# A change to a kernel

A Trainium2 kernel in Tile. Each change is traced through the code before it is run; then its result is given, and at the end why.

## The inputs

From the reference program:

~~~python
D_MODEL = 1024
BATCH = 1
SEQ = 256
DEPTH = 2
N_EVEN = (DEPTH + 1) // 2
N_ODD = DEPTH // 2
D_FF = 2816
RMS_EPS = 1e-6
MIX_WIDTH = D_MODEL
GMLP_WIDTH = MIX_WIDTH // 2
GMLP_GROUPS = 4
GMLP_GROUP_DIM = GMLP_WIDTH // GMLP_GROUPS
GMLP_CHUNK = 128
MOBA_WIDTH = MIX_WIDTH - GMLP_WIDTH
MOBA_HEAD_DIM = 128
MOBA_HEADS = MOBA_WIDTH // MOBA_HEAD_DIM
MOBA_BLOCK = 256
MOBA_TOPK = 3
MOBA_Q_CHUNK = 64
ROPE_THETA = 500000.0
ROT_DIM = MOBA_HEAD_DIM // 4
HYB_IN_WIDTH = 2 * GMLP_WIDTH + 3 * MOBA_WIDTH
CONV_WIDTH = 3
CONV_DIM = D_MODEL
NEG_INF = -1e30
kernel_name = 'hybrid_gmlp_moba_shortconv_macaron'
_drawn_inputs = setup_inputs
def setup_inputs(seed: int = 0) -> dict:
    key = jax.random.key(seed)
    ks = jax.random.split(key, 16)
    def nrm(k, shape, fan_in):
        return jax.random.normal(k, shape, jnp.float32) * (fan_in ** -0.5)
    def gain(k, shape):
        return 1.0 + 0.02 * jax.random.normal(k, shape, jnp.float32)
    return {
        'x': jax.random.normal(ks[0], (BATCH, SEQ, D_MODEL), jnp.float32),
        'positions': jnp.broadcast_to(jnp.arange(SEQ, dtype=jnp.int32)[None, :], (BATCH, SEQ)),
        'ffn_norm': gain(ks[1], (DEPTH, 2, D_MODEL)),
        'ffn_w_gate': nrm(ks[2], (DEPTH, 2, D_MODEL, D_FF), D_MODEL),
        'ffn_w_up': nrm(ks[3], (DEPTH, 2, D_MODEL, D_FF), D_MODEL),
        'ffn_w_down': nrm(ks[4], (DEPTH, 2, D_FF, D_MODEL), D_FF),
        'mix_norm': gain(ks[5], (DEPTH, D_MODEL)),
        'hyb_w_in': nrm(ks[6], (N_EVEN, D_MODEL, HYB_IN_WIDTH), D_MODEL),
        'gmlp_v_norm': gain(ks[7], (N_EVEN, GMLP_WIDTH)),
        'gmlp_w_s': nrm(ks[8], (N_EVEN, GMLP_GROUPS, GMLP_CHUNK, GMLP_CHUNK), GMLP_CHUNK),
        'gmlp_b_s': 1.0 + 0.1 * jax.random.normal(ks[9], (N_EVEN, GMLP_GROUPS, GMLP_CHUNK), jnp.float32),
        'hyb_w_out': nrm(ks[10], (N_EVEN, MIX_WIDTH, D_MODEL), MIX_WIDTH),
        'conv_w_in': nrm(ks[11], (N_ODD, D_MODEL, 3 * CONV_DIM), D_MODEL),
        'conv_w': nrm(ks[12], (N_ODD, CONV_WIDTH, CONV_DIM), CONV_WIDTH),
        'conv_w_out': nrm(ks[13], (N_ODD, CONV_DIM, D_MODEL), CONV_DIM),
        'final_norm': gain(ks[14], (D_MODEL,)),
    }
def setup_inputs(seed=0):
    import zlib
    import numpy as np
    out = dict(_drawn_inputs(seed))
    spreads = {}
    factors = {'ffn_norm': 2.903, 'gmlp_v_norm': 24.603, 'final_norm': 8.257, 'gmlp_b_s': 3.157}
    for name, (base, spread) in spreads.items():
        noise = np.random.default_rng([zlib.crc32(name.encode()), seed]).standard_normal(out[name].shape)
        drawn = base * np.exp(spread * noise) if base else spread * noise
        out[name] = jnp.asarray(drawn.astype(out[name].dtype))
    for name, factor in factors.items():
        out[name] = (out[name] * factor).astype(out[name].dtype)
    return out
~~~

## The kernel

This version passes the check below. Parts that the changes do not touch are left out, as marked.

~~~python
import math
from contextlib import ExitStack
import numpy as np
import concourse.bass as bass
import concourse.tile as tile
from concourse import mybir
from concourse._compat import with_exitstack
F32 = mybir.dt.float32
FR = mybir.dt.float32r
I32 = mybir.dt.int32
AF = mybir.ActivationFunctionType
ALU = mybir.AluOpType
AX = mybir.AxisListType
PSUM = bass.MemoryType.PSUM
P = 128
S = 256
NT = S // P
D = 1024
KB = D // P
FF = 2816
FB = FF // P
EPS = 1e-6
H = 4
HD = 128
HALF = 16
NEG = -1e30
RAW_BUFS = 5
HI_BUFS = 4
LO_BUFS = 4
AHEAD = 3
ORDER = "nnsnsnsnssnsnsnsnsnssnsssn"
class Item:
    def __init__(self, loads, split, sums=(), drop=None):
        self.loads, self.sums, self.split = loads, sums, split
        self.drop = [split] if drop is None else drop
class Weights:
    def __init__(self, nc, pool, items):
        self.nc, self.pool, self.items = nc, pool, items
        self.src = [load for item in items for load in item.loads]
        self.loaded = self.summed = self.highs = self.lows = self.used = 0
        self.raw, self.parts, self.queue = {}, {}, []
        self.free = [f"raw{i}" for i in range(RAW_BUFS)]
    def load_piece(self, i, s, e):
        name, src = self.src[i]
        if name not in self.raw:
            tag = self.free.pop(0)
            self.raw[name] = self.pool.tile(list(src.shape), F32, tag=tag, bufs=1, name="raw"), tag
            self.loaded = i + 1
        self.nc.sync.dma_start(self.raw[name][0][:, s:e], src[:, s:e])
    def load(self):
        while self.loaded < len(self.src) and self.free:
            self.load_piece(self.loaded, 0, self.src[self.loaded][1].shape[1])
    def tile(self, i):
        return self.raw[self.items[i].split][0]
    def part(self, i, tag):
        parts = self.parts.setdefault(i, {})
        if tag not in parts:
            parts[tag] = self.pool.tile(list(self.tile(i).shape), FR, tag=tag,
                                        bufs=HI_BUFS if tag == "whi" else LO_BUFS, name=f"{tag}{i}")
        return parts[tag]
    def sums(self, n):
        while self.summed < min(len(self.items), n):
            for dst, x, y, op in self.items[self.summed].sums:
                self.nc.vector.tensor_tensor(self.raw[dst][0], self.raw[x][0], self.raw[y][0], op=op)
            self.summed += 1
    def high(self, i, s, e):
        self.nc.scalar.activation(self.part(i, "whi")[:, s:e], self.tile(i)[:, s:e], AF.Copy)
        self.highs = i + 1
    def low(self, i, s, e):
        hi, lo, raw = self.part(i, "whi"), self.part(i, "wlo"), self.tile(i)
        self.nc.vector.tensor_tensor(lo[:, s:e], raw[:, s:e], hi[:, s:e].bitcast(F32), op=ALU.subtract)
        self.lows = i + 1
        if e == raw.shape[1]:
            for name in self.items[i].drop:
                self.free.append(self.raw.pop(name)[1])
            self.load()
    def afterwards(self, fn):
        self.queue.append(fn)
    def catch_up(self):
        n = min(len(self.items), self.used + AHEAD)
        while self.highs < n:
            self.sums(self.highs + 1)
            self.high(self.highs, 0, self.tile(self.highs).shape[1])
        self.flush(min(len(self.items), self.used + AHEAD - 1))
        self.sums(self.used + AHEAD + 1)
    def flush(self, n=None):
        while self.lows < (self.highs if n is None else n):
            self.low(self.lows, 0, self.tile(self.lows).shape[1])
        queue, self.queue = self.queue, []
        for fn in queue:
            fn()
    def next(self, later=False):
        i = self.used
        self.used += 1
        if not later:
            self.catch_up()
        parts = self.parts.pop(i)
        return parts["whi"], parts["wlo"]
@with_exitstack
def block_kernel(ctx: ExitStack, tc: tile.TileContext, a, out):
    nc = tc.nc
    const = ctx.enter_context(tc.tile_pool(name="const", bufs=1))
    wpool = ctx.enter_context(tc.tile_pool(name="w", bufs=1))
    act = ctx.enter_context(tc.tile_pool(name="act", bufs=1))
    psum = ctx.enter_context(tc.tile_pool(name="psum", bufs=1, space=PSUM))
    ctx.enter_context(tc.manual_schedule())
    turns = {"ps": 0, "m": 0}
    def ps(i=None):
        if i is None:
            i = turns["ps"] = (turns["ps"] + 1) % 3
        return psum.tile([P, 2, 512], F32, tag=f"ps{i}", bufs=1, name="ps")
    def misc(i=None):
        if i is None:
            i = turns["m"] = (turns["m"] + 1) % 2
        return psum.tile([P, 512], F32, tag=f"m{i}", bufs=1, name="misc")
    def cols(w):
        return w.rearrange("(kb p) c -> p kb c", p=P)
    names = iter(range(1 << 20))
    def chunk(src):
        name = next(names)
        return Item([(name, src)], name)
    def plain_unit(g, u, c):
        for k in range(0, KB, 4):
            for w in (g, u):
                yield chunk(w[:, k:k + 4, c])
    def sum_unit(g, u, c):
        b11, b12, b21, b22 = (next(names) for _ in range(4))
        lo, hi = slice(0, 4), slice(4, 8)
        yield Item([(b11, u[:, lo, c])], b11, drop=[])
        yield Item([(b12, g[:, lo, c])], b11, [(b11, b11, b12, ALU.subtract)], drop=[])
        yield Item([(b22, g[:, hi, c])], b11, [(b11, b11, b22, ALU.subtract)], drop=[])
        yield Item([], b22, drop=[])
        yield Item([], b12, [(b12, b12, b22, ALU.add)], drop=[b12, b22])
        yield Item([(b21, u[:, hi, c])], b21, drop=[])
        yield Item([], b11, [(b11, b11, b21, ALU.add)], drop=[b11, b21])
    def unit_cols(j):
        return slice(256 + j * 512, 256 + (j + 1) * 512)
    def ffn_items(l, s, natural):
        g, u, d = (cols(a[n][l, s]) for n in ("ffn_w_gate", "ffn_w_up", "ffn_w_down"))
        yield chunk(g[:, :, :256])
        yield chunk(u[:, :, :256])
        plain = (i for j in (0, 2, 4) for i in plain_unit(g, u, unit_cols(j)))
        sums = (i for j in (1, 3) for i in sum_unit(g, u, unit_cols(j)))
        for c in ORDER:
            yield next(plain if c == "n" else sums)
        if natural:
            for c in range(2):
                for f in range(0, FB, 4):
                    yield chunk(d[:, f:min(f + 4, FB), c * 512:(c + 1) * 512])
        else:
            for dp in range(KB // 2):
                for f in range(0, FB, 8):
                    yield chunk(d[:, f:min(f + 8, FB), dp * 256:(dp + 1) * 256])
    def all_items():
        yield from ffn_items(0, 0, False)
        w = cols(a["hyb_w_in"][0])
        u = 0
        for c in (2, 3, 1, None, 4, None):
            if c is None:
                yield chunk(w[:, :, u * 256:(u + 1) * 256])
                u += 1
            else:
                for k in range(0, KB, 4):
                    yield chunk(w[:, k:k + 4, c * 512:(c + 1) * 512])
        w = cols(a["hyb_w_out"][0])
        for c in range(4):
# ... lines 167 to 177 left out
    W = Weights(nc, wpool, list(all_items()))
    ident = const.tile([P, P], F32, name="ident")
# ... lines 180 to 182 left out
    ones = const.tile([P, P], F32, name="ones")
    nc.vector.memset(ones, 1.0)
    causal = const.tile([P, NT * P], F32, name="causal")
# ... lines 186 to 188 left out
    warm = const.tile([P, 1], F32, name="warm")
    gains = {}
    def gain_rows(dma, sources):
        rows = act.tile([P, P], F32, tag="rows", bufs=2, name="rows")
        nc.vector.memset(rows, 0.0)
        r0 = 0
        for _, v in sources:
            dma.dma_start(rows[r0:r0 + v.shape[0]], v)
            r0 += v.shape[0]
        def columns():
            m = misc(1)
            nc.tensor.transpose(m[:, :P], rows, ident)
            g = const.tile([P, r0], F32, name=f"gains_{sources[0][0]}")
            nc.vector.tensor_copy(g, m[:, :r0])
            c = 0
            for name, v in sources:
                gains[name] = g[:, c:c + v.shape[0]]
                c += v.shape[0]
        return columns
    def gain(name, i):
        return gains[name][:, i:i + 1]
    def mm_t(dst, w, x, start, stop):
        whi, wlo = w
        nc.tensor.matmul(dst, whi, x, start=start, stop=False, skip_group_check=True)
        nc.tensor.matmul(dst[:, :S], wlo, x[:, :S], start=False, stop=stop, skip_group_check=True)
    def mm_run(dst, ws, xs, start, stop):
        n = len(xs)
        for k in range(0, n, 2):
            for i in (k, k + 1):
                nc.tensor.matmul(dst, ws[i][0], xs[i], start=start and i == 0, stop=False, skip_group_check=True)
            for i in (k, k + 1):
                nc.tensor.matmul(dst[:, :S], ws[i][1], xs[i][:, :S], start=False, stop=stop and i == n - 1,
                                 skip_group_check=True)
    def mm_s(dst, w, x, start, stop):
        whi, wlo = w
        nc.tensor.matmul(dst[:, :S], whi, x[:, :S], start=start, stop=False, skip_group_check=True)
        nc.tensor.matmul(dst[:, :S], whi, x[:, S:], start=False, stop=False, skip_group_check=True)
        nc.tensor.matmul(dst[:, :S], wlo, x[:, :S], start=False, stop=stop, skip_group_check=True)
    def mm_n(dst, x, w, start, stop):
        (whi, wlo), (xhi, xlo) = w, x
        nc.tensor.matmul(dst, xhi, whi, start=start, stop=False, skip_group_check=True)
        nc.tensor.matmul(dst, xhi, wlo, start=False, stop=False, skip_group_check=True)
        nc.tensor.matmul(dst, xlo, whi, start=False, stop=stop, skip_group_check=True)
    def rsqrt(dst, src, scale, bias=EPS):
        n = src.shape[-1]
        def tmp(name, dtype=F32):
            return act.tile([P, n], dtype, tag=f"rs_{name}{n}", bufs=1, name=f"rs_{name}")
        v, h, q, z = tmp("v"), tmp("h", I32), tmp("q"), tmp("z")
        nc.vector.tensor_scalar(v, src, scale, bias, op0=ALU.mult, op1=ALU.add)
# ... lines 238 to 248 left out
    def rsqrt_root(dst, src, scale, bias):
        v, q, y = (act.tile([P, 1], F32, tag=f"rr_{name}", bufs=1, name=f"rr_{name}") for name in "vqy")
        nc.scalar.activation(y, src, AF.Sqrt, scale=scale, bias=bias)
        nc.vector.tensor_scalar(v, src, scale, bias, op0=ALU.mult, op1=ALU.add)
        nc.vector.reciprocal(y, y)
        nc.vector.scalar_tensor_tensor(q, y, -0.5, y, op0=ALU.mult, op1=ALU.mult)
        nc.vector.tensor_tensor(q, q, v, op=ALU.mult)
        nc.vector.scalar_tensor_tensor(dst, q, 1.5, y, op0=ALU.add, op1=ALU.mult)
    def half(t, b):
        return t[:, b * S:(b + 1) * S]
    xT = [const.tile([P, 2 * S], F32, name=f"xT{c}") for c in range(KB // 2)]
    class Norm:
        def __init__(self, gain_of):
            self.gain_of = gain_of
            self.x = [None] * KB
            self.acc = act.tile([P, 2 * S], F32, tag="acc", bufs=1, name="acc")
            self.sums = self.rstd = self.rbc = None
        def parts(self, c, src):
            for b in range(2):
                d = 2 * c + b
                self.x[d] = act.tile([P, 2 * S], FR, tag=f"x{d}", name=f"x{d}")
                nc.scalar.activation(half(self.x[d], 0), half(src, b), AF.Copy, scale=self.gain_of(d))
            for b in range(2):
                d = 2 * c + b
                hi, lo = half(self.x[d], 0), half(self.x[d], 1)
                nc.vector.scalar_tensor_tensor(lo, half(src, b), self.gain_of(d), hi.bitcast(F32),
                                               op0=ALU.mult, op1=ALU.subtract)
        def squares(self, c):
            if c == 0:
                nc.scalar.activation(self.acc, xT[c], AF.Square)
            else:
                sq = act.tile([P, 2 * S], F32, tag="sq", bufs=2, name="sq")
                nc.scalar.activation(sq, xT[c], AF.Square)
                nc.vector.tensor_tensor(self.acc, self.acc, sq, op=ALU.add)
            if c == KB // 2 - 1:
                self.sums = act.tile([P, S], F32, tag="sums", bufs=1, name="sums")
                nc.vector.tensor_tensor(self.sums, half(self.acc, 0), half(self.acc, 1), op=ALU.add)
        def column(self):
            m = misc()
            for t in range(NT):
                nc.tensor.matmul(m[:, t:t + 1], self.sums[:, t * P:(t + 1) * P], ones[:, :1], start=True, stop=True)
            self.rstd = act.tile([P, NT], F32, tag="rstd", bufs=1, name="rstd")
            rsqrt(self.rstd, m[:, :NT], 1.0 / D)
            self.diag = act.tile([P, NT, P], F32, tag="sums", bufs=1, name="diag")
            for t in range(NT):
                nc.vector.tensor_scalar(self.diag[:, t], ident, self.rstd[:, t:t + 1], None, op0=ALU.mult)
        def broadcast(self):
            m = misc()
            nc.tensor.matmul(m[:, :S], ones, self.diag.rearrange("p t i -> p (t i)"), start=True, stop=True)
            self.rbc = act.tile([P, 1, S], F32, tag="rbc", bufs=1, name="rbc")
            nc.scalar.activation(self.rbc[:, 0], m[:, :S], AF.Copy)
            self.rbc2 = self.rbc.to_broadcast([P, 2, S])
    def residual(norm, y, scale):
        for c in y:
            for b in range(2):
                nc.vector.scalar_tensor_tensor(pair(xT[c]), y[c][:, :, b * S:(b + 1) * S], scale, pair(xT[c]),
                                               op0=ALU.mult, op1=ALU.add)
        for c in y:
            norm.parts(c, xT[c])
    def pair(t):
        return t.rearrange("p (b s) -> p b s", b=2)
    def big(name, dtype=F32):
        return act.tile([P, 2, 512], dtype, tag="h", bufs=11, name=name)
    def split(src, j, late=False):
        x = big(f"hx{j}", FR)
        hi, lo = x[:, :, :S], x[:, :, S:]
        nc.scalar.activation(hi, pair(src), AF.Copy)
        def low():
            nc.vector.tensor_tensor(lo, pair(src), hi.bitcast(F32), op=ALU.subtract)
        if late:
            W.afterwards(low)
        else:
            low()
        return [x[:, b] for b in range(2)]
    def copied(p, tag):
        r = act.tile([P, 2 * S], F32, tag=tag, bufs=2, name=tag)
        nc.scalar.activation(pair(r), p, AF.Copy)
        return r
    def added(p, tag):
        r = copied(p[:, :, S:], tag)
        nc.vector.tensor_tensor(pair(r), pair(r), p[:, :, :S], op=ALU.add)
        return r
    def by_token(x, row, tag):
        r = x if len(x.shape) == 2 else act.tile([P, 2 * S], F32, tag=tag, bufs=2, name=tag)
        nc.vector.tensor_tensor(pair(r), pair(x) if len(x.shape) == 2 else x, row.to_broadcast([P, 2, S]),
                                op=ALU.mult)
        return r
    def wcol(w, k, c):
        return w[0][:, k, c * P:(c + 1) * P], w[1][:, k, c * P:(c + 1) * P]
    def t_step(tiles, k, x, start, stop, mm=mm_t):
        for w, p in tiles:
            for b in range(2):
                mm(p[:, b], wcol(w, k, b), x, start, stop)
    def open_pairs(xs, order=range(KB), mm=mm_t):
        tiles = [(W.next(later=i > 0), ps()) for i in range(2)]
        W.flush(W.used + 1)
        order = list(order)
        for k in order:
            t_step(tiles, k, xs[k], k == order[0], k == order[-1], mm)
        return [p for _, p in tiles]
    def t_pair(xs, mid=None, mm=None, p=None):
        w, p = W.next(), p or ps()
        for b in range(2):
            if b and mid is not None:
                mid()
            if mm is None:
                mm_run(p[:, b], [wcol(w, k, b) for k in range(len(xs))], xs, True, True)
                continue
            for k in range(len(xs)):
                mm(p[:, b], wcol(w, k, b), xs[k], k == 0, k == len(xs) - 1)
        return p
    def out_projection(h, norm, order):
        ys = open_pairs(h, order)
        W.catch_up()
        residual(norm, dict(enumerate(ys)), 1.0)
        done = range(2)
        for c in range(2, KB // 2):
            y = t_pair(h)
            for d in done:
                norm.squares(d)
            residual(norm, {c: y}, 1.0)
            done = [c]
        norm.squares(c)
    class Sums:
        def __init__(self, norm):
            self.norm, self.parts = norm, []
        def gained(self):
            self.xg = [big(f"xg{k}").rearrange("p a (b s) -> p (a b) s", b=2) for k in range(2)]
            for d in range(KB):
                nc.scalar.activation(self.xg[d // 4][:, d % 4], half(xT[d // 2], d % 2), AF.Copy,
                                     scale=self.norm.gain_of(d))
            self.tmp = [big(f"xs{i}") for i in range(2)]
        def x(self, t, k):
            return self.xg[k][:, :, t * P:(t + 1) * P]
        def make(self, i):
            f = [self.tmp[j // 2][:, j % 2].rearrange("p (b i) -> p b i", b=4) for j in range(4)]
            if i == 0:
                nc.vector.tensor_tensor(f[0], self.x(1, 1), self.x(1, 0), op=ALU.subtract)
            elif i == 1:
                nc.vector.scalar_tensor_tensor(f[1], f[0], -1.0, self.x(0, 0), op0=ALU.mult, op1=ALU.subtract)
            elif i == 2:
                nc.vector.tensor_tensor(f[2], self.x(0, 1), f[1], op=ALU.add)
            else:
                nc.vector.tensor_tensor(f[3], self.x(1, 0), self.x(0, 0), op=ALU.subtract)
            r = big(f"xp{i}", FR)
            src = self.tmp[i // 2][:, i % 2]
            nc.scalar.activation(r[:, 0], src, AF.Copy)
            nc.vector.tensor_tensor(r[:, 1], src, r[:, 0].bitcast(F32), op=ALU.subtract)
            self.parts.append([[r[:, j, k * P:(k + 1) * P] for j in range(2)] for k in range(4)])
    room = {}
    def ffn(norm, nxt, hooks=None, opened=None, squares=None):
        h = [None] * FB
        later = []
        def run_later():
            fn = later.pop(0) if later else None
            if fn is not None:
                fn()
        def gated(g, u):
            s, v = (by_token(x, norm.rbc, tag) for x, tag in ((g, "ev_g"), (u, "ev_u")))
            nc.scalar.activation(s, s, AF.Silu)
            nc.vector.tensor_tensor(v, s, v, op=ALU.mult)
            h[:2] = split(v, 0, True)
        def turned(v, f, n):
            def turn(q):
                m = misc(1)
                for b in range(2):
                    for t in range(NT):
                        o = (2 * q + b) * P
                        nc.tensor.transpose(m[:, b * S + t * P:b * S + (t + 1) * P], v[t][:, o:o + P], ident)
                h[f + 2 * q:f + 2 * q + 2] = split(m, f + 2 * q)
            later.extend([None] * n + [lambda: turn(0)] + [None] * (2 - n) + [lambda: turn(1)])
        def x_at(t, d):
            return tuple(half(norm.x[d], j)[:, t * P:(t + 1) * P] for j in range(2))
        def times(u, t, dst, src):
            nc.vector.scalar_tensor_tensor(dst, u, norm.rstd[:, t:t + 1], src, op0=ALU.mult, op1=ALU.mult)
        def silu(dst, g, t):
            nc.scalar.activation(dst, g, AF.Silu, scale=norm.rstd[:, t:t + 1])
        def plain(f):
            p, s = [None, None], []
            for i in range(2):
                for j in range(2):
                    w = W.next()
                    if i == 0:
                        p[j] = ps((last + 2 * j) % 3)
                    for kk in range(4):
                        for t in range(NT):
                            mm_n(p[j][:, t], x_at(t, 4 * i + kk), (w[0][:, kk], w[1][:, kk]), i + kk == 0, i + kk == 4)
                    if i and j == 0:
                        for t in range(NT):
                            s.append(act.tile([P, 512], F32, tag="ev_g", bufs=2, name="s"))
                            silu(s[t], p[0][:, t], t)
                    if i and j == 1:
                        v = [act.tile([P, 512], F32, tag="ev_u", bufs=2, name="v") for t in range(NT)]
                        for t in range(NT):
                            times(p[1][:, t], t, v[t], s[t])
                        turned(v, f, 1)
                    yield
        def summed(f):
            p, b = ps((last + 1) % 3), misc(0)
            a, c = p[:, 0], p[:, 1]
            if "sums" not in room:
                room["sums"] = act.tile([P, 4, 512], F32, tag="xn", bufs=1, name="r")
            p1, s0, s1 = (room["sums"][:, i] for i in range(3))
            def product(dst, x, first, last):
                w = W.next()
                for kk in range(4):
                    mm_n(dst, x(kk), (w[0][:, kk], w[1][:, kk]), first and kk == 0, last and kk == 3)
            def add(dst, x, y):
                nc.vector.tensor_tensor(dst, x, y, op=ALU.add)
            product(a, lambda k: x_at(0, k), True, True)
            nc.scalar.activation(p1, a, AF.Copy)
            yield
            product(c, lambda k: xs.parts[0][k], True, True)
            add(s1, p1, c)
            yield
            product(b, lambda k: xs.parts[1][k], True, True)
            add(s0, p1, b)
            yield
            product(c, lambda k: xs.parts[2][k], False, True)
            add(s0, s0, c)
            silu(s0, s0, 0)
            yield
            product(b, lambda k: xs.parts[3][k], False, True)
            add(s1, s1, b)
            silu(s1, s1, 1)
            yield
            product(a, lambda k: x_at(0, 4 + k), False, True)
            times(a, 0, s0, s0)
            yield
            product(b, lambda k: x_at(1, 4 + k), False, True)
            add(p1, p1, b)
            times(p1, 1, s1, s1)
            turned([s0, s1], f, 2)
            yield
        last = turns["ps"]
        xs = Sums(norm)
        pairs = opened or open_pairs(norm.x)
        if not opened:
            xs.gained()
            xs.make(0)
            xs.make(1)
        g0, u0 = (added(p, tag) for p, tag in zip(pairs, ("ev_g", "ev_u")))
        W.catch_up()
        turns["ps"] = (last + 2) % 3
        steps = {"n": (i for j in (0, 2, 4) for i in plain(2 + 4 * j)),
                 "s": (i for j in (1, 3) for i in summed(2 + 4 * j))}
        def first():
            gated(g0, u0)
        if opened:
            head = {0: [squares, xs.gained], 1: [norm.column, lambda: xs.make(0)], 2: [norm.broadcast, first],
                    3: [lambda: xs.make(1)]}
        else:
            head = {0: [norm.column], 1: [norm.broadcast], 2: [first]}
        head[5], head[6] = [lambda: xs.make(2)], [lambda: xs.make(3)]
        for i, kind in enumerate(ORDER):
            next(steps[kind])
            run_later()
            for fn in head.get(i, ()):
                fn()
            if hooks and i in hooks:
                hooks[i]()
        later[:] = [fn for fn in later if fn is not None]
        if nxt is None:
            return h, run_later
        for c in range(KB // 2):
            y = ps()
            for f0 in range(0, FB, 8):
                w = W.next()
                for b in range(2):
                    run_later()
                    n = min(8, FB - f0)
                    mm_run(y[:, b], [wcol(w, i, b) for i in range(n)], h[f0:f0 + n], f0 == 0, f0 + n == FB)
            residual(nxt, {c: y}, 0.5)
            nxt.squares(c)
        return None
    small = {}
    def load_small():
        small["turn"] = gain_rows(nc.sync, [
            ("mix", a["mix_norm"].rearrange("l (b p) -> (l b) p", p=P)),
            ("vn", a["gmlp_v_norm"].rearrange("l (b p) -> (l b) p", p=P)),
            ("cw", a["conv_w"].rearrange("l i (b p) -> (l i b) p", p=P))])
        pos = small["pos"] = const.tile([P, NT], I32, name="pos_i")
        nc.sync.dma_start(pos, a["positions"][0].rearrange("(t p) -> p t", p=P))
        invf = small["invf"] = const.tile([P, HALF], F32, name="invf")
        nc.sync.dma_start(invf, bass.AP(tensor=a["inv_freq"].tensor, offset=a["inv_freq"].offset,
                                        ap=[[0, P], [1, HALF]]))
        w_s = small["w"] = act.tile([P, H, P], F32, tag="sq", bufs=2, name="w_s")
        nc.sync.dma_start(w_s, a["gmlp_w_s"][0].rearrange("g t s -> t g s"))
        b_bc = small["b"] = act.tile([P, H, P], F32, tag="z", bufs=2, name="b_bc")
# ... lines 538 to 541 left out
    def v3(x):
        return x.rearrange("p (t i) -> p t i", t=NT)
    def angles():
        n = NT * HALF
        def tmp(name):
            return const.tile([P, n], F32, name=name)
        posf = const.tile([P, NT, 1], F32, name="posf")
# ... lines 549 to 570 left out
    def sines():
        ang, ng = small["ang"]
        sn, cs = (const.tile([P, NT * HALF], F32, name=name) for name in ("sin1", "cos1"))
        nc.scalar.activation(sn, ang, AF.Sin)
        nc.scalar.activation(cs, ng, AF.Sin)
        small["sc"] = sn, cs
    def tables():
        sn, cs = small["sc"]
        cc = const.tile([P, NT, 1, 2, HALF], F32, name="cos2")
        ss = const.tile([P, NT, 1, 2, HALF], F32, name="sin2")
        for j in range(2):
            nc.vector.tensor_copy(cc[:, :, 0, j], v3(cs))
        nc.vector.tensor_scalar(ss[:, :, 0, 0], v3(sn), -1.0, None, op0=ALU.mult)
        nc.vector.tensor_copy(ss[:, :, 0, 1], v3(sn))
        small["rot"] = cc, ss
    def turn_small():
        wp = misc(1)
        for g in range(H):
            nc.tensor.transpose(wp[:, g * P:(g + 1) * P], small["w"][:, g], ident)
        w_t = small["wt"] = act.tile([P, H, P], F32, tag="z", bufs=2, name="w_t")
        nc.scalar.activation(w_t.rearrange("p g t -> p (g t)"), wp, AF.Copy)
    turn = gain_rows(nc.scalar, [("ffn", a["ffn_norm"].rearrange("l s (b p) -> (l s b) p", p=P))])
    nc.scalar.activation(warm, ones[:, :1], AF.Silu)
    xin = act.tile([P, NT, D], F32, tag="xn", bufs=1, name="xin")
    x_src = a["x"][0].rearrange("(t p) d -> p t d", p=P)
    def load_x(c):
        nc.sync.dma_start(xin[:, :, c * S:(c + 1) * S], x_src[:, :, c * S:(c + 1) * S])
    load_x(0)
    for c in range(KB // 2):
        W.load_piece(0, 2 * c, 2 * c + 2)
        for j in ((1,), (2, 3), (), ())[c]:
            load_x(j)
        W.load_piece(1, 2 * c, 2 * c + 2)
    W.load_piece(2, 0, 4)
    m = misc()
    for _ in range(6):
        nc.tensor.matmul(m[:, :P], ones, ones, start=True, stop=True)
    turn()
    norm = Norm(lambda d: gain("ffn", d))
    turned = []
    def turn_x(c, p):
        for b in range(2):
            for t in range(NT):
                nc.tensor.transpose(p[:, b * S + t * P:b * S + (t + 1) * P],
                                    xin[:, t, (2 * c + b) * P:(2 * c + b + 1) * P], ident)
        turned.append(p)
    def prepare(c):
        s, e = 2 * c, 2 * c + 2
        W.high(0, s, e)
        W.low(0, s, e)
        norm.parts(c, turned[c])
        W.high(1, s, e)
        W.low(1, s, e)
    for c in range(2):
        turn_x(c, misc())
        prepare(c)
    opened = [(tuple(W.part(i, tag) for tag in ("whi", "wlo")), ps()) for i in range(2)]
    for k in range(KB):
        t_step(opened, k, norm.x[k], k == 0, k == KB - 1)
        if k == 1:
            p = ps()
            for c in range(2, KB // 2):
                turn_x(c, p[:, c - 2])
            for c in range(2, KB // 2):
                prepare(c)
    for _ in opened:
        W.next(later=True)
    for c in (2, 3):
        nc.vector.tensor_copy(xT[c], turned[c])
    W.high(2, 0, 4)
    W.low(2, 0, 4)
    for c in (0, 1):
        nc.scalar.activation(xT[c], turned[c], AF.Copy)
    def squares():
        for c in range(KB // 2):
            norm.squares(c)
    def start_hybrid():
        sines()
        turn_small()
    nxt = Norm(lambda d: gain("mix", d))
    ffn(norm, nxt, {8: load_small, 13: angles, 21: lambda: small["turn"](), 22: start_hybrid, 23: tables}, [p for _, p in opened], squares)
    norm = nxt
    last = turns["ps"]
    def hps(i):
        turns["ps"] = (last + 1 + i) % 3
        return ps(turns["ps"])
    def project(i, mid=None):
        p = hps(i)
        for c in range(2):
            w = W.next()
            for kk in range(4):
                k = 4 * c + kk
                for t in range(NT):
                    mm_n(p[:, t], tuple(half(norm.x[k], j)[:, t * P:(t + 1) * P] for j in range(2)),
                         (w[0][:, kk], w[1][:, kk]), k == 0, k == KB - 1)
            if c == 0 and mid is not None:
                mid()
        return p
    def scaled(p, name, func=AF.Copy):
        r = big(name)
        for t in range(NT):
            nc.scalar.activation(r[:, t], p[:, t], func, scale=norm.rstd[:, t:t + 1])
        return [r[:, t] for t in range(NT)]
    def rotary(xs):
        cc, ss = small["rot"]
        for t, x in enumerate(xs):
            v = x.rearrange("p (h e) -> p h e", h=H)
            rot = v[:, :, :2 * HALF].rearrange("p h (j i) -> p h j i", j=2)
            ta = act.tile([P, H, 2, HALF], F32, tag="rot_a", bufs=2, name="rot_a")
            tb = act.tile([P, H, 2, HALF], F32, tag="rot_b", bufs=2, name="rot_b")
            nc.vector.tensor_tensor(ta, rot, cc[:, t].to_broadcast([P, H, 2, HALF]), op=ALU.mult)
            for j in range(2):
                nc.vector.tensor_tensor(tb[:, :, j], rot[:, :, 1 - j], ss[:, t, :, j].to_broadcast([P, H, HALF]),
                                        op=ALU.mult)
            nc.vector.tensor_tensor(rot, ta, tb, op=ALU.add)
    def heads_t(xs, name, i):
        r, p = big(name), hps(i)
        for t, x in enumerate(xs):
            for h in range(H):
                nc.tensor.transpose(p[:, t, h * P:(h + 1) * P], x[:, h * P:(h + 1) * P], ident)
        for t in range(NT):
            nc.scalar.activation(r[:, t], p[:, t], AF.Copy)
        return [r[:, t] for t in range(NT)]
# ... lines 694 to 696 left out
    def take_q():
        state["q"] = scaled(q_ps, "q")
        rotary(state["q"])
    k_ps = project(1, take_q)
    norm.broadcast()
    def take_k():
        state["k"] = scaled(k_ps, "k")
        rotary(state["k"])
        state["qt"] = heads_t(state["q"], "qT", 0)
# ... lines 706 to 708 left out
    ssq = act.tile([P, NT], F32, tag="ssq", name="ssq")
    for t in range(NT):
        junk = act.tile([P, 512], F32, tag="ev_g", bufs=2, name="junk")
# ... lines 712 to 714 left out
    def scores():
# ... lines 716 to 725 left out
        for pr, sp, t, n in ((pr0[:, 0], s0p, 0, 4), (pr1[:, 0], s1p[:, 0], 1, 2), (pr1[:, 1], s1p[:, 1], 1, 2)):
# ... lines 727 to 730 left out
            mx = act.tile([P, H], F32, tag="mx", bufs=3, name="mx")
            sm = act.tile([P, H], F32, tag="sm", bufs=3, name="sm")
# ... lines 733 to 738 left out
        r2 = act.tile([P, NT], F32, tag="vrstd", name="vrstd")
# ... lines 740 to 742 left out
    def normalize():
        for t, n, pr, sm in groups:
            nc.vector.reciprocal(sm[:, :n], sm[:, :n])
            nc.vector.tensor_tensor(pr, pr, sm[:, :n, None].to_broadcast([P, n, (t + 1) * P]), op=ALU.mult)
    def gate(p):
        u = act.tile([P, 2 * S], F32, tag="ev_u", bufs=2, name="u")
        nc.vector.tensor_tensor(pair(u), p[:, :, :S], norm.rbc2, op=ALU.mult)
        nc.scalar.activation(u, u, AF.Gelu_apprx_tanh)
        return u
    def gated(c, u):
        nc.vector.tensor_tensor(mixed[c], mixed[c], u, op=ALU.mult)
        return split(mixed[c], f"c{c}")
    u_ps = t_pair(norm.x, scores, mm_s, hps(0))
    u0 = gate(u_ps)
# ... lines 757 to 796 left out
    def attend():
        o_ps = [misc(), misc()]
        for c in range(2):
            p = o_ps[c]
            for b in range(2):
                h = 2 * c + b
                hs = slice(h * P, (h + 1) * P)
                nc.tensor.matmul(half(p, b), v_sb[0][:, hs], pt_a[c][:, b], start=True, stop=False)
                nc.tensor.matmul(p[:, b * S + P:(b + 1) * S], v_sb[1][:, hs], pt_b[:, h], start=False, stop=True)
        for c in range(2):
            heads.extend(split(o_ps[c], f"c{c + 2}"))
    def mix_and_attend():
        mix()
        attend()
# ... lines 811 to 813 left out
    nxt = Norm(lambda d: gain("ffn", KB + d))
    out_projection(cat, nxt, (0, 1, 4, 5, 6, 7, 2, 3))
    norm = nxt
    nxt = Norm(lambda d: gain("ffn", 2 * KB + d))
    ffn(norm, nxt)
    norm = nxt
    nxt = Norm(lambda d: gain("mix", KB + d))
    ffn(norm, nxt)
    norm = nxt
    conv = []
    def convolve(c, cp, xp, r2):
        z = act.tile([P, 2, S + 2], F32, tag="z", bufs=2, name="z")
# ... lines 826 to 836 left out
        nc.vector.tensor_tensor(pair(y), pair(y), norm.rbc2, op=ALU.mult)
        return y
    def conv_pair():
        return t_pair(norm.x, mm=mm_s)[:, :, :S]
    first = []
# ... lines 842 to 850 left out
    r2bc = act.tile([P, S], F32, tag="sums", bufs=1, name="r2bc")[:, None, :]
    nc.vector.tensor_tensor(r2bc, norm.rbc, norm.rbc, op=ALU.mult)
# ... lines 853 to 862 left out
    nxt = Norm(lambda d: gain("ffn", 3 * KB + d))
    out_projection(conv, nxt, range(KB))
    norm = nxt
    g_bc = [act.tile([P, 512], F32, tag="z", bufs=2, name=f"g_bc{c}") for c in range(2)]
    def load_final():
        for c in range(2):
            nc.sync.dma_start(g_bc[c], bass.AP(tensor=a["final_norm"].tensor,
                                               offset=a["final_norm"].offset + c * 512, ap=[[0, P], [1, 512]]))
    def back():
        for c in range(2):
            p2 = ps(1 + c)
            for t in range(NT):
                p = p2[:, t]
                for j in range(4):
                    src = xT[2 * c + j // 2][:, (j % 2) * S + t * P:(j % 2) * S + (t + 1) * P]
                    nc.tensor.transpose(p[:, j * P:(j + 1) * P], src, ident)
            for t in range(NT):
                p = p2[:, t]
                nc.vector.tensor_copy(xn[:, t, c * 512:(c + 1) * 512], p)
    h, run_later = ffn(norm, None, {8: load_final})
    xn = act.tile([P, NT, D], F32, tag="xn", bufs=1, name="xn")
    def down(y, w, f0, fs, t, lo, hi):
        ts_ = slice(t * P, (t + 1) * P)
        for f in fs:
            mm_n(y, tuple(half(h[f], j)[:, ts_] for j in range(2)), (w[0][:, f - f0, lo:hi], w[1][:, f - f0, lo:hi]),
                 f == 0, f == FB - 1)
    def finish(y, t, lo, hi, part):
        o = xn[:, t, lo:hi]
        nc.vector.scalar_tensor_tensor(o, y, 0.5, o, op0=ALU.mult, op1=ALU.add)
        junk = act.tile([P, 512], F32, tag="ev_g", bufs=2, name="junk")
        nc.scalar.activation(junk[:, :hi - lo], o, AF.Square, accum_out=part)
    def gained(t, lo, hi):
        nc.vector.tensor_tensor(xn[:, t, lo:hi], xn[:, t, lo:hi], g_bc[lo // 512][:, lo % 512:(hi - 1) % 512 + 1], op=ALU.mult)
    sums = [act.tile([P, 4], F32, tag="ssq_f", bufs=2, name=f"ssq_f{t}") for t in range(NT)]
    base = [act.tile([P, 1], F32, tag="base", bufs=2, name=f"base{t}") for t in range(NT)]
    rf = [act.tile([P, 1], F32, tag="rfin", bufs=2, name=f"rfin{t}") for t in range(NT)]
    blocks = [range(f, min(f + 4, FB)) for f in range(0, FB, 4)]
    p0 = ps(0)
# ... lines 901 to 920 left out
    last = [(fs, W.next()) for fs in blocks[3:]]
    for t in range(NT):
        for j, (y, lo, hi) in enumerate(y1[t]):
# ... lines 924 to 931 left out
            else:
                rsqrt_root(rf[t], sums[t][:, 1 + j:2 + j], 1.0 / D, base[t])
                o = act.tile([P, 512], F32, tag="sq", bufs=2, name="out_a")
                nc.scalar.activation(o, xn[:, t, :512], AF.Copy, scale=rf[t])
                nc.sync.dma_start(out[0, t * P:(t + 1) * P, :512], o)
                o = act.tile([P, 512], F32, tag="ev_u", bufs=2, name="out_b")
# ... lines 938 to 942 left out
_INS = ["x", "positions", "ffn_norm", "ffn_w_gate", "ffn_w_up", "ffn_w_down", "mix_norm", "hyb_w_in", "gmlp_v_norm",
        "gmlp_w_s", "gmlp_b_s", "hyb_w_out", "conv_w_in", "conv_w", "conv_w_out", "final_norm"]
def kernel(**inputs):
# ... lines 946 to 949 left out
    def give(name, v):
        arrays[f"in_{name}"] = v
        args[name] = nc.dram_tensor(f"in_{name}", v.shape, mybir.dt.from_np(v.dtype), kind="ExternalInput").ap()
# ... lines 953 to 955 left out
    out = nc.dram_tensor("out", (1, S, D), F32, kind="ExternalOutput").ap()
# ... lines 957 to 961 left out
~~~

## The check

Each version is built for the chip and then run in the instruction-level simulator with its race detector on. The run must end, and the outputs must be finite and agree with the reference within bounds. A version can fail by a data race, a semaphore race, a deadlock, NaN or inf, wrong values, a read of memory that it has not written, or a refusal by the build. The simulator fills memory that was never written with NaN and refuses most reads of bytes that still belong to an earlier tile. Tile gives a tile its slot at its first write; tiles of one tag take their slots in the order in which the code first writes them, while other ready work may be reordered; a deadlock over slots is found when the kernel is built. The race detector takes semaphore waits and drains, with what follows from them, as order. Queue order serves between TensorE's matmuls and transposes, except in the row-tile case below; on another engine it does not order a compute instruction's write after an earlier compute instruction's read, whatever the distance. It also counts as data races, when nothing orders them, two engines on one PSUM bank and 32-partition quadrant, reads included; two matmuls from different row tiles of one tiling mode into one bank and quadrant; and two Pool instructions in which different Q7 cores both read or both write the same 16 partitions, the cores being counted from each operand's start partition. A wait on an engine's compute instruction covers its earlier compute instructions. Most reads of SBUF or PSUM bytes last written under another tensor's name are refused, padding included.

## Change 1, to the kernel above

~~~diff
--- before.py
+++ after.py
@@ -28,7 +28,8 @@
 HI_BUFS = 4
 LO_BUFS = 4
 AHEAD = 3
-ORDER = "nnsnsnsnssnsnsnsnsnssnsssn"
+ORDERS = {"first": ((0, 1, 2, 4), (3,), "nnnsnnsnnsnnsnnsnnsnnsn"),
+          "other": ((0, 2, 4), (1, 3), "nnsnsnsnssnsnsnsnsnssnsssn")}
 class Item:
     def __init__(self, loads, split, sums=(), drop=None):
         self.loads, self.sums, self.split = loads, sums, split
@@ -44,12 +45,16 @@
         name, src = self.src[i]
         if name not in self.raw:
             tag = self.free.pop(0)
-            self.raw[name] = self.pool.tile(list(src.shape), F32, tag=tag, bufs=1, name="raw"), tag
+            shape = [P, src[0].shape[1], sum(part.shape[2] for part in src)]
+            self.raw[name] = self.pool.tile(shape, F32, tag=tag, bufs=1, name="raw"), tag
             self.loaded = i + 1
-        self.nc.sync.dma_start(self.raw[name][0][:, s:e], src[:, s:e])
+        at = 0
+        for part in src:
+            self.nc.sync.dma_start(self.raw[name][0][:, s:e, at:at + part.shape[2]], part[:, s:e])
+            at += part.shape[2]
     def load(self):
         while self.loaded < len(self.src) and self.free:
-            self.load_piece(self.loaded, 0, self.src[self.loaded][1].shape[1])
+            self.load_piece(self.loaded, 0, self.src[self.loaded][1][0].shape[1])
     def tile(self, i):
         return self.raw[self.items[i].split][0]
     def part(self, i, tag):
@@ -116,7 +121,7 @@
     def cols(w):
         return w.rearrange("(kb p) c -> p kb c", p=P)
     names = iter(range(1 << 20))
-    def chunk(src):
+    def chunk(*src):
         name = next(names)
         return Item([(name, src)], name)
     def plain_unit(g, u, c):
@@ -126,23 +131,24 @@
     def sum_unit(g, u, c):
         b11, b12, b21, b22 = (next(names) for _ in range(4))
         lo, hi = slice(0, 4), slice(4, 8)
-        yield Item([(b11, u[:, lo, c])], b11, drop=[])
-        yield Item([(b12, g[:, lo, c])], b11, [(b11, b11, b12, ALU.subtract)], drop=[])
-        yield Item([(b22, g[:, hi, c])], b11, [(b11, b11, b22, ALU.subtract)], drop=[])
+        yield Item([(b11, [u[:, lo, c]])], b11, drop=[])
+        yield Item([(b12, [g[:, lo, c]])], b11, [(b11, b11, b12, ALU.subtract)], drop=[])
+        yield Item([(b22, [g[:, hi, c]])], b11, [(b11, b11, b22, ALU.subtract)], drop=[])
         yield Item([], b22, drop=[])
         yield Item([], b12, [(b12, b12, b22, ALU.add)], drop=[b12, b22])
-        yield Item([(b21, u[:, hi, c])], b21, drop=[])
+        yield Item([(b21, [u[:, hi, c]])], b21, drop=[])
         yield Item([], b11, [(b11, b11, b21, ALU.add)], drop=[b11, b21])
     def unit_cols(j):
         return slice(256 + j * 512, 256 + (j + 1) * 512)
     def ffn_items(l, s, natural):
         g, u, d = (cols(a[n][l, s]) for n in ("ffn_w_gate", "ffn_w_up", "ffn_w_down"))
-        yield chunk(g[:, :, :256])
-        yield chunk(u[:, :, :256])
-        plain = (i for j in (0, 2, 4) for i in plain_unit(g, u, unit_cols(j)))
-        sums = (i for j in (1, 3) for i in sum_unit(g, u, unit_cols(j)))
-        for c in ORDER:
-            yield next(plain if c == "n" else sums)
+        for k in range(0, KB, 4):
+            yield chunk(g[:, k:k + 4, :256], u[:, k:k + 4, :256])
+        plain, summed, order = ORDERS["other" if l or s else "first"]
+        steps = {"n": (i for j in plain for i in plain_unit(g, u, unit_cols(j))),
+                 "s": (i for j in summed for i in sum_unit(g, u, unit_cols(j)))}
+        for c in order:
+            yield next(steps[c])
         if natural:
             for c in range(2):
                 for f in range(0, FB, 4):
@@ -298,6 +304,11 @@
             self.rbc = act.tile([P, 1, S], F32, tag="rbc", bufs=1, name="rbc")
             nc.scalar.activation(self.rbc[:, 0], m[:, :S], AF.Copy)
             self.rbc2 = self.rbc.to_broadcast([P, 2, S])
+    def x_at(norm, t, d):
+        return tuple(half(norm.x[d], j)[:, t * P:(t + 1) * P] for j in range(2))
+    def opening(norm, p, k, w):
+        for t in range(NT):
+            mm_n(p[:, t], x_at(norm, t, k), (w[0][:, k % 4], w[1][:, k % 4]), k == 0, k == KB - 1)
     def residual(norm, y, scale):
         for c in y:
             for b in range(2):
@@ -347,7 +358,7 @@
             t_step(tiles, k, xs[k], k == order[0], k == order[-1], mm)
         return [p for _, p in tiles]
     def t_pair(xs, mid=None, mm=None, p=None):
-        w, p = W.next(), p or ps()
+        w, p = W.next(), ps() if p is None else p
         for b in range(2):
             if b and mid is not None:
                 mid()
@@ -398,27 +409,20 @@
     room = {}
     def ffn(norm, nxt, hooks=None, opened=None, squares=None):
         h = [None] * FB
-        later = []
+        later, free = [], [0]
         def run_later():
             fn = later.pop(0) if later else None
             if fn is not None:
                 fn()
-        def gated(g, u):
-            s, v = (by_token(x, norm.rbc, tag) for x, tag in ((g, "ev_g"), (u, "ev_u")))
-            nc.scalar.activation(s, s, AF.Silu)
-            nc.vector.tensor_tensor(v, s, v, op=ALU.mult)
-            h[:2] = split(v, 0, True)
+        def turn(v, f, q, m):
+            for b in range(2):
+                for t in range(NT):
+                    o = (2 * q + b) * P
+                    nc.tensor.transpose(m[:, b * S + t * P:b * S + (t + 1) * P], v[t][:, o:o + P], ident)
+            h[f:f + 2] = split(m, f)
         def turned(v, f, n):
-            def turn(q):
-                m = misc(1)
-                for b in range(2):
-                    for t in range(NT):
-                        o = (2 * q + b) * P
-                        nc.tensor.transpose(m[:, b * S + t * P:b * S + (t + 1) * P], v[t][:, o:o + P], ident)
-                h[f + 2 * q:f + 2 * q + 2] = split(m, f + 2 * q)
-            later.extend([None] * n + [lambda: turn(0)] + [None] * (2 - n) + [lambda: turn(1)])
-        def x_at(t, d):
-            return tuple(half(norm.x[d], j)[:, t * P:(t + 1) * P] for j in range(2))
+            fns = [lambda q=q: turn(v, f + 2 * q, q, misc(1 - q * free[0])) for q in range(2)]
+            later.extend([None] * n + fns[:1] + [None] * (2 - n) + fns[1:])
         def times(u, t, dst, src):
             nc.vector.scalar_tensor_tensor(dst, u, norm.rstd[:, t:t + 1], src, op0=ALU.mult, op1=ALU.mult)
         def silu(dst, g, t):
@@ -429,10 +433,10 @@
                 for j in range(2):
                     w = W.next()
                     if i == 0:
-                        p[j] = ps((last + 2 * j) % 3)
+                        p[j] = ps((last + 2 + j) % 3)
                     for kk in range(4):
                         for t in range(NT):
-                            mm_n(p[j][:, t], x_at(t, 4 * i + kk), (w[0][:, kk], w[1][:, kk]), i + kk == 0, i + kk == 4)
+                            mm_n(p[j][:, t], x_at(norm, t, 4 * i + kk), (w[0][:, kk], w[1][:, kk]), i + kk == 0, i + kk == 4)
                     if i and j == 0:
                         for t in range(NT):
                             s.append(act.tile([P, 512], F32, tag="ev_g", bufs=2, name="s"))
@@ -455,7 +459,7 @@
                     mm_n(dst, x(kk), (w[0][:, kk], w[1][:, kk]), first and kk == 0, last and kk == 3)
             def add(dst, x, y):
                 nc.vector.tensor_tensor(dst, x, y, op=ALU.add)
-            product(a, lambda k: x_at(0, k), True, True)
+            product(a, lambda k: x_at(norm, 0, k), True, True)
             nc.scalar.activation(p1, a, AF.Copy)
             yield
             product(c, lambda k: xs.parts[0][k], True, True)
@@ -472,42 +476,57 @@
             add(s1, s1, b)
             silu(s1, s1, 1)
             yield
-            product(a, lambda k: x_at(0, 4 + k), False, True)
+            product(a, lambda k: x_at(norm, 0, 4 + k), False, True)
             times(a, 0, s0, s0)
             yield
-            product(b, lambda k: x_at(1, 4 + k), False, True)
+            product(b, lambda k: x_at(norm, 1, 4 + k), False, True)
             add(p1, p1, b)
             times(p1, 1, s1, s1)
             turned([s0, s1], f, 2)
             yield
-        last = turns["ps"]
+        last = (turns["ps"] + (1 if opened is not None else 0)) % 3
         xs = Sums(norm)
-        pairs = opened or open_pairs(norm.x)
-        if not opened:
+        if opened is not None:
+            p0 = opened
+        else:
+            p0 = ps()
+            for k in range(KB):
+                if k % 4 == 0:
+                    w = W.next(later=k > 0)
+                opening(norm, p0, k, w)
+            W.flush(W.used + 2)
             xs.gained()
             xs.make(0)
+            norm.column()
             xs.make(1)
-        g0, u0 = (added(p, tag) for p, tag in zip(pairs, ("ev_g", "ev_u")))
-        W.catch_up()
-        turns["ps"] = (last + 2) % 3
-        steps = {"n": (i for j in (0, 2, 4) for i in plain(2 + 4 * j)),
-                 "s": (i for j in (1, 3) for i in summed(2 + 4 * j))}
         def first():
-            gated(g0, u0)
-        if opened:
-            head = {0: [squares, xs.gained], 1: [norm.column, lambda: xs.make(0)], 2: [norm.broadcast, first],
-                    3: [lambda: xs.make(1)]}
+            s = act.tile([P, NT, S], F32, tag="ev_g", bufs=2, name="s")
+            v = act.tile([P, NT, S], F32, tag="ev_u", bufs=2, name="v")
+            for t in range(NT):
+                silu(s[:, t], p0[:, t, :S], t)
+            for t in range(NT):
+                times(p0[:, t, S:], t, v[:, t], s[:, t])
+            later.extend([None] * (opened is None) + [lambda: turn([v[:, t] for t in range(NT)], 0, 0, misc(1))])
+        if opened is not None:
+            head = {0: [squares], 1: [norm.column, first], 2: [xs.gained], 3: [lambda: xs.make(0)], 4: [lambda: xs.make(1)]}
         else:
-            head = {0: [norm.column], 1: [norm.broadcast], 2: [first]}
+            W.catch_up()
+            head = {0: [first]}
         head[5], head[6] = [lambda: xs.make(2)], [lambda: xs.make(3)]
-        for i, kind in enumerate(ORDER):
+        turns["ps"] = (last + 1) % 3
+        plain_units, sum_units, order = ORDERS["first" if opened is not None else "other"]
+        steps = {"n": (i for j in plain_units for i in plain(2 + 4 * j)),
+                 "s": (i for j in sum_units for i in summed(2 + 4 * j))}
+        for i, kind in enumerate(order):
             next(steps[kind])
             run_later()
             for fn in head.get(i, ()):
                 fn()
             if hooks and i in hooks:
                 hooks[i]()
-        later[:] = [fn for fn in later if fn is not None]
+        rest = [fn for fn in later if fn is not None]
+        later[:] = [None, lambda: [fn() for fn in rest[:-2]]] + rest[-2:]
+        free[0] = 1
         if nxt is None:
             return h, run_later
         for c in range(KB // 2):
@@ -597,10 +616,9 @@
         nc.sync.dma_start(xin[:, :, c * S:(c + 1) * S], x_src[:, :, c * S:(c + 1) * S])
     load_x(0)
     for c in range(KB // 2):
-        W.load_piece(0, 2 * c, 2 * c + 2)
+        W.load_piece(c // 2, 2 * (c % 2), 2 * (c % 2) + 2)
         for j in ((1,), (2, 3), (), ())[c]:
             load_x(j)
-        W.load_piece(1, 2 * c, 2 * c + 2)
     W.load_piece(2, 0, 4)
     m = misc()
     for _ in range(6):
@@ -615,25 +633,25 @@
                                     xin[:, t, (2 * c + b) * P:(2 * c + b + 1) * P], ident)
         turned.append(p)
     def prepare(c):
-        s, e = 2 * c, 2 * c + 2
-        W.high(0, s, e)
-        W.low(0, s, e)
+        i, s = c // 2, 2 * (c % 2)
+        W.high(i, s, s + 2)
+        W.low(i, s, s + 2)
         norm.parts(c, turned[c])
-        W.high(1, s, e)
-        W.low(1, s, e)
     for c in range(2):
         turn_x(c, misc())
         prepare(c)
-    opened = [(tuple(W.part(i, tag) for tag in ("whi", "wlo")), ps()) for i in range(2)]
+    opened = ps()
+    p = ps()
+    for c in range(2, KB // 2):
+        turn_x(c, p[:, c - 2])
     for k in range(KB):
-        t_step(opened, k, norm.x[k], k == 0, k == KB - 1)
+        if k in (0, 4):
+            w = [W.part(k // 4, tag) for tag in ("whi", "wlo")]
+        opening(norm, opened, k, w)
         if k == 1:
-            p = ps()
-            for c in range(2, KB // 2):
-                turn_x(c, p[:, c - 2])
             for c in range(2, KB // 2):
                 prepare(c)
-    for _ in opened:
+    for _ in range(2):
         W.next(later=True)
     for c in (2, 3):
         nc.vector.tensor_copy(xT[c], turned[c])
@@ -648,7 +666,7 @@
         sines()
         turn_small()
     nxt = Norm(lambda d: gain("mix", d))
-    ffn(norm, nxt, {8: load_small, 13: angles, 21: lambda: small["turn"](), 22: start_hybrid, 23: tables}, [p for _, p in opened], squares)
+    ffn(norm, nxt, {4: load_small, 12: angles, 14: lambda: small["turn"](), 20: start_hybrid, 21: tables}, opened, squares)
     norm = nxt
     last = turns["ps"]
     def hps(i):
~~~

### Trace

1. The diff, hunk by hunk:
   - `ORDERS` replaces `ORDER`, with one list for the first ffn and one for the others.
   - `load_piece` and `load` take a list of sources and fill column ranges of one raw tile (tags raw0 to raw4).
   - `chunk(*src)`; `sum_unit` wraps its sources in lists; `ffn_items` opens with two gate+up chunks [P,4,512].
   - New `x_at` and `opening`; `t_pair` tests `p is None`.
   - In `ffn`, `turn`/`turned` may use m0 once `free[0]` is 1; `plain` takes banks last+2 and last; `first` replaces `gated`; `broadcast` goes; the tail of `later` is regrouped.
   - The prologue loads, splits and opens by half-K; the hook indices move.

2. Order counts. "nnnsnnsnnsnnsnnsnnsnnsn" is nnns, six times nns, then n: 16 n and 7 s. Four plain units of 4 and one sum unit of 7 need exactly that. "other" holds 12 n and 14 s for 3 and 2 units. Neither `next` runs out. The hooks 4, 12, 14, 20 and 21 lie below 23, so each fires.

3. Raw loads. Each raw tile is at most P×4×512 or 8×256 floats, 8 KiB as before. The pieces are (0,0:2), (0,2:4), (1,0:2), (1,2:4), then 2. Each piece is two DMAs to columns 0–255 and 256–511, so all 512 columns are written. `prepare(1)` ends item 0 with e=4, so it drops the tile and loads 3, 4 and 5; `prepare(3)` does so for item 1. Every read of a raw range has a DMA for that range ahead of it.

4. Does the first order run out of its five raw slots? Items: s0=5 (b11), s1=8 (b12), s2=11 (b22), s3=14, s4=17, s5=20 (b21), s6=23. At `high(u+2)`, items up to u are already lowered. For item 13 the held raws are b11, b12, b22, 12 and 13: five, which fits. For 16: three sums, 15 and 16, again five. `low(17)` drops b12 and b22. Sum updates: at the end of `catch_up`, item u+3's sums run with lows through u+1. So b11 changes for item 8 after item 5 is lowered, and for 11 after 8 is lowered. No raw is missing or altered early.

5. Split slots. Item 2's `next` makes used=3 and highs 3, 4 and 5; the live whi are 2–5, four of `HI_BUFS = 4`. In the other ffns `W.next()` at U gives highs U+4 and lows U+3; `W.flush(W.used + 2)` lowers U+3, so wlo holds U to U+3. The next high reuses U, whose matmuls are already emitted. No wait points forward.

6. Opening arithmetic. `mm_n(p[:, t], x_at(norm, t, k), (w[0][:, k % 4], ...))` has a [P,128] stationary and a 512-wide moving operand, one 2 KiB bank per t. `start` at k==0 is the only clearing matmul in that bank, and the PSUM page of the Trainium skill has later ones accumulate where the bit is set. At k=0..3 part 0 and x0–x3 come from `prepare(0)` and `prepare(1)`; part 1 and x4–x7 come from `prepare(2)` and `prepare(3)`, emitted at k==1, before k=4 fetches them. Columns 0–255 are gate and 256–511 are up, matching `p0[:, t, :S]` and `p0[:, t, S:]`.

7. PSUM tags. First ffn: `opened` is ps1, the turned tile ps2, turns=2, last=0. Plain takes ps2 and ps0; ps2's readers (`parts`, `tensor_copy(xT[c])`) precede `ffn`. Summed takes ps1, first at i=3; `first` reads p0 at i=1. Other ffns: p0 is last+1, read at i=0, and summed starts at i=2. ACT's `silu` and DVE's `times` on one bank are linked by s, and Tile serializes the bank. Down restarts at last+2 after all reads are emitted.

8. m0 and m1. Summed's b holds m0 from its third step to its last. Could a turn or the column land there meanwhile? `free[0]` is 0 inside the loop, so turns use m1. `column` runs at i=1 or before the loop, ahead of b's first write. `free[0] = 1` comes after the loop, when b's last add is emitted. The dropped `broadcast` shifts the `misc()` parity by one; `attend` takes both tags either way. `mix`, `scores` and `angles` are partly left out.

9. Queue. First: [turn] at i=1 pops at 2. Units finish at 4, 10 and 16 and pop by 7, 13 and 19. The sum finishes at 21 and the last plain at 22, leaving four functions. Other: entries drain by 20, then 24 and 25 leave four as well. The tail becomes None, both sum turns, t0, t1. Down needs h[0:8] on call 1 (made early), h[8:16] on call 3 (h[14:18] made on call 2) and h[16:22] on call 5 (made on call 4). No None reaches `mm_run`.

10. Does the sum unit's v outlive its storage? In "other" the second unit writes p1 at 15 and s1 at 17; the first unit's turns are emitted at 15 and 16, and read only s0 and s1. The final `xn` shares that tag: formerly the sum turns took calls 1 and 2, now both fall on call 2, so a `back()` that waited for both still does. Lines 901–920 are left out, including any use of m0 there.

11. Tag "h", 11 slots. First: h0, xg×2, xs0, xp0, xp1, h1, xs1, xp2, xp3, h2 make 11 by i=7. xg and xs end by `make(3)`; xp0–xp3 end at 6, 9, 12 and 15. That leaves room for h3, h4 (11, 13) and h5, h6 (17, 19). Other: ten are taken by i=6, four of which end by `make(3)`; seven h's by i=20 and at most three xp's fit. The final eleven h's find every xp dead.

12. Dependencies of the moved work. `parts[0]` is made at 3 and used at 6; `parts[1]` 4 then 9; `parts[2]` and `parts[3]` at 5 and 6, ahead of 12 and 15. `other` makes 0 and 1 before the loop, 2 at 5 (used at 8) and 3 at 6 (used at 9). `squares` at 0 precedes `column` at 1, and `rstd` precedes both `silu` and `times`. ev_u: first's v is read at i=2, before plain's v at 4 or 5. `rbc` is no longer read in `ffn`; the printed hybrid calls `norm.broadcast()` itself, and the conv call falls in left-out lines on its own norm. `load_small` at 4 takes sq after the squares' reads, and `angles` at 12 precedes `sines` at 20.

13. Weighing: no printed line gives a missing write, an unordered access or a slot cycle. The riskiest new access is the turn into m0 after the loop; `free[0] = 1`, placed after the last step of `summed`, closes it in the printed code. The residual risk is the hidden final projection, should it hold m0 before the fourth `run_later`. The forecast is a pass.

Verdict before the run: it passes the check (chance of passing: 82 in 100).

### Result

The version passed the check.

## Why change 1 passed

A near version deadlocked:

~~~text
DeadlockException: Deadlock detected!
Tile ps_400 (needed by I-409, InstMatmult from kernel.py::235) is waiting for a slot of tag 'ps1' of pool 'psum' (bufs=1); all of that tag's slots are held by ps_153.
Tile s_394 (needed by I-396, InstActivation from kernel.py::429) is waiting for a slot of tag 'ev_g' of pool 'act' (bufs=2); all of that tag's slots are held by s_390, s_392.
Tile raw_407 (needed by I-408, InstDMACopy from kernel.py::53) is waiting for a slot of tag 'raw2' of pool 'w' (bufs=1); all of that tag's slots are held by raw_237.
If the tiles on a line above must be live at the same time, raise bufs= for their tag or give some of them another tag.
[cut]
~~~

From that version to this one:

~~~diff
--- before.py
+++ after.py
@@ -509,5 +509,5 @@
             later.extend([None] * (opened is None) + [lambda: turn([v[:, t] for t in range(NT)], 0, 0, misc(1))])
         if opened is not None:
-            head = {0: [squares, xs.gained], 1: [norm.column, lambda: xs.make(0)], 2: [first], 3: [lambda: xs.make(1)]}
+            head = {0: [squares], 1: [norm.column, first], 2: [xs.gained], 3: [lambda: xs.make(0)], 4: [lambda: xs.make(1)]}
         else:
             W.catch_up()
~~~

The fragile place is where `first` sits relative to the first plain unit. `first` is the last reader of the opening tile in ps1, and `summed` asks for ps1 at i=3. `first` also needs a slot of `ev_g`, which has `bufs=2`.

The line `1: [norm.column, first]` runs `first` before the plain unit's third step, at i=2, which takes two `ev_g` tiles. `norm.column`, listed ahead of it, supplies `norm.rstd`.

The near version had `2: [first]`, so the head ran after that third step. The message fits: s_390 and s_392, likely the plain unit's two `s` tiles, hold `ev_g`, and s_394, likely `first`'s `s`, waits. Those two are released only by `times(p[1][:, t], t, v[t], s[t])` at i=4, after matmuls written behind I-409. I-409 waits for ps_400 on ps1, held by ps_153, likely `opened`, which `first` has not read. The circle closes. The raw2 line is likely a consequence.

The deciding rule comes from the check, the message and the kernel: tiles of one tag are first written in code order, all slots held means waiting, and `tc.manual_schedule()` keeps each engine in the written order. Here `first` takes its slot first, and its own reads free it for the plain unit's second `s`. The moves of `xs.gained` and the `make` calls are not what the message names.

On a chip. No chip run of this version is shown, and a pass in the simulator leaves that open.

The trace in hindsight. The forecast was right. One sentence of step 3 is too wide: of the five pieces it lists, piece 2 is a plain chunk with one source, so it is one DMA over all 512 columns, not two; the step's conclusion that all columns are written stands. Step 7 came nearest: it placed `first` at i=1 and the first `summed` step, which takes ps1, at i=3, half of the near version's circle. The other half, `ev_g` with two slots against the plain unit's two `s` tiles at i=2, was never counted; step 12 checked `ev_u` only. Step 13 named the m0 turn as the riskiest access, not this slot order. The pass settles in the simulator the doubt of steps 10 and 13 about m0 in the left-out lines 901–920; step 8 also left `mix`, `scores` and `angles` open.

To carry over. Under `tc.manual_schedule()`, when a reader of a held PSUM tile is moved among interleaved steps, check every tag that reader must allocate: its slots must not all be held by tiles whose release waits for matmuls written behind the next request for that PSUM tile.
